# A change to a kernel

A Trainium2 kernel in raw Bass. Each change is traced through the code before it is run; then its result is given, and at the end why.

## The inputs

From the reference program:

~~~python
D_MODEL = 1024
BATCH = 1
SEQ = 512
DEPTH = 2
DEC_BATCH = 8
DEC_SEQ = 4
PAST_LEN = 2048
PAGE_SIZE = 128
H_A = 4
DK_A = 64
DV_A = 128
GATE_RANK = 16
GATE_TAU = 16.0
CHUNK = 64
H_B = 8
P_B = 64
N_B = 64
G_B = 2
CONV_W = 4
D_B = H_B * P_B
CONV_DIM = D_B + 2 * G_B * N_B
POOL_WINDOWS = (2, 4, 8, 16)
POOL_GROUP = 128
D_C = len(POOL_WINDOWS) * POOL_GROUP
POOL_BUF = max(POOL_WINDOWS) - 1
H_D = 8
HD_D = 64
D_D = H_D * HD_D
MOBA_BLOCK = 256
MOBA_TOPK = 3
MOBA_QBLOCK = 32
ROT_DIM = HD_D // 4
ROPE_THETA = 500000.0
N_GROUPS = 4
EXP_PER_GROUP = 8
TOP_FINE = 2
D_EXPERT = 256
D_AB_OUT = H_A * DV_A + D_B
D_CD_OUT = D_C + D_D
DN_ALPHA = (2 * DEPTH) ** 0.25
DN_BETA = (8 * DEPTH) ** -0.25
LN_EPS = 1e-5
RMS_EPS = 1e-6
kernel_name = 'hybrid_gla_ssd_pool_moba_hmoe_step'
~~~

The reference program's inputs, by name, type and shape:

~~~text
x_prompt: float32 [1, 512, 1024]
x_sample: float32 [8, 4, 1024]
state_gla: float32 [8, 4, 64, 128]
state_ssm: float32 [8, 8, 64, 64]
state_conv: float32 [8, 3, 768]
state_pool: float32 [8, 15, 512]
cache_k: float32 [160, 128, 8, 64]
cache_v: float32 [160, 128, 8, 64]
page_table: int32 [8, 16]
ab_w_in: float32 [1024, 2840]
ab_w_gate2: float32 [16, 256]
ab_b_gate: float32 [256]
ab_gla_norm: float32 [128]
ab_conv_w: float32 [4, 768]
ab_conv_b: float32 [768]
ab_dt_bias: float32 [8]
ab_a_log: float32 [8]
ab_d_skip: float32 [8]
ab_ssm_norm: float32 [512]
ab_w_out: float32 [1024, 1024]
cd_w_in: float32 [1024, 2048]
cd_w_pool: float32 [4, 128, 128]
cd_pool_scale: float32 [512]
cd_w_out: float32 [1024, 1024]
moe_w_coarse: float32 [2, 1024, 4]
moe_b_coarse: float32 [2, 4]
moe_w_fine: float32 [2, 4, 1024, 8]
moe_b_fine: float32 [2, 4, 8]
moe_w_gate_up: float32 [2, 4, 8, 1024, 512]
moe_w_down: float32 [2, 4, 8, 256, 1024]
ln_g: float32 [2, 2, 1024]
ln_b: float32 [2, 2, 1024]
~~~

## The kernel

This version passes the check below. Parts that the changes do not touch are left out, as marked.

~~~python
from contextlib import ExitStack
import numpy as np
import concourse.bass as bass
from concourse import mybir
F32 = mybir.dt.float32
I32 = mybir.dt.int32
ALU = mybir.AluOpType
ACT = mybir.ActivationFunctionType
AX = mybir.AxisListType
D = 1024
KD = D // 128
SEQ, NB, NS = 512, 8, 4
NTOK = SEQ + NB * NS
TILES = [(t, 128) for t in range(4)] + [(4, NB * NS)]
# ... lines 15 to 18 left out
PAST, PAGE, NPG = 2048, 128, 16
# ... lines 20 to 22 left out
NE, SLOT, DE = 32, 64, 256
# ... lines 24 to 27 left out
def places():
# ... lines 29 to 32 left out
    at = np.zeros(SLOT, int)
    at[partition] = rank
    return np.concatenate([at, at + SLOT])
def constants():
# ... lines 37 to 54 left out
    for g, w in enumerate(WINDOWS):
# ... lines 56 to 80 left out
    at, cols, out = 0, {}, []
    for name, a in parts.items():
        a = np.asarray(a, np.float32).reshape(128, -1)
        cols[name] = (at, at + a.shape[1])
        at += a.shape[1]
# ... lines 86 to 90 left out
    def add(self, ins):
        ins.then_inc(self.sem, 1)
        self.n += 1
    def wait(self):
        self.eng.wait_ge(self.sem, self.n)
    def step(self, ins):
        self.add(ins)
        self.wait()
# ... lines 99 to 103 left out
    def sb(self, name, shape, dt=F32):
        return self.enter_context(self.nc.sbuf_tensor(f"{self.name}_{name}", shape, dt))
# ... lines 106 to 115 left out
def tok0(t):
    return 128 * t
# ... lines 118 to 140 left out
def load_rows(sp, y, y_dram, y_in, tiles):
    for t, P in tiles:
        for k in range(2):
            row = ROWS * k + tok0(t)
# ... lines 145 to 147 left out
    for t, P in ORDER[1:]:
        pool.wait_ge(y_in[t], 32)
        nc.gpsimd.tensor_tensor(y[t][:P, 0, :], y[t][:P, 0, :], y[t][:P, 1, :], ALU.add).then_inc(paired, 1)
def final_stage(nc, name, C, X, xT, y_dram, E, out):
    with Scope(nc, name) as s:
# ... lines 153 to 163 left out
        def parts(i):
            return (slice(0, D // 2), slice(D // 2, D)) if i == 4 else (slice(0, D),)
        @block.sync
        def _(sp):
            load_rows(sp, y, y_dram, y_in, ORDER[2:])
            done = 0
            for i, (t, P) in enumerate(ORDER):
                dst = out[0][0, tok0(t):tok0(t) + P, :] if t < 4 else out[1].rearrange("b s d -> (b s) d")
# ... lines 172 to 180 left out
        def _(pe):
            pe.wait_ge(line_in, 32)
            for a, (dst, out_sem) in enumerate(((g, g_out), (b, b_out))):
# ... lines 184 to 271 left out
def mixer_ab(nc, A, C, consts, X, xT, pages, kpages, row, wide, back, ahead):
    HALF = NTOK // 2
    with Scope(nc, "ab") as s:
        w = [x[:, :].rearrange("p (k n) -> p k n", k=KD) for x in wide] + [s.sb("w2", [128, KD, 512])]
        I = MixerInputs(A, s)
# ... lines 277 to 279 left out
        xbcC, Cz = s.sb("xbcC", [128, 6, NTOK]), s.sb("Cz", [128, 2, NTOK])
        gT, ends = s.sb("gT", [128, NTOK]), s.sb("ends", [128, 6, 3 + NB * 3])
        las, lam, lams = s.sb("las", [128, 5, 8]), s.sb("lam", [128, 4, 2, 8]), s.sb("lams", [32, NB, 8])
        vS, zS, rS = (s.sb(x, [32, 512]) for x in ("vS", "zS", "rS"))
        v2 = [s.sb(f"v{i}", [128, 512]) for i in range(2)]
        eb, enb, esuf = s.sb("eb", [128, 2, 128]), s.sb("enb", [128, 2, 128]), s.sb("esuf", [128, 256])
        Qz, kd, kend = s.sb("Qz", [128, 2, 2, 128]), s.sb("kd", [128, 2, 128]), s.sb("kend", [128, 256])
        ecum, el, elh = [s.sb(f"ecum{i}", [128, 16]) for i in range(2)], s.sb("el", [128, 64]), s.sb("elh", [128, 8, 4])
# ... lines 288 to 294 stand in the diff
        z20, r20, yo0 = s.sb("z0", [128, 512]), s.sb("r0", [128, 512]), s.sb("yo0", [128, 1024])
        spare = X[:, :, :].rearrange("p t n -> p (t n)")
        G0 = spare[:, 0:2048].rearrange("p (f b n) -> p f b n", f=2, b=NB)
        S0 = spare[:, 2048:4096].rearrange("p (b n) -> p b n", b=NB)
# ... lines 299 to 307 left out
        BT = xbcC[:, 4, :]
        pa, pb, pr1 = ahead
        px, pr0, pc, p6, p7 = (s.ps(f"{i}") for i in range(5))
        ps = [pa, pb, px, pr0, pr1, pc, p6, p7]
        (summed, by_act, by_dve, dv, ac, gd_in, small_in, const_in, table_in, state_in, norm_in, heads_exp, convolved,
         ends_in, log_in, soft_in, silu_x) = (s.sem(x) for x in (
             "summed", "by_act", "by_dve", "dve_steps", "act_steps", "gates_in", "small_in", "consts_in", "table_in",
             "states_in", "norms_in", "heads_exp", "convolved", "ends_ready", "log_ready", "soft_ready", "silu_x"))
        (based, rowed, crossed, sums_out, exps, later_in, decayed, carried, wexp, weighed, att, masked, upd, states, outs, y_out, o_out,
         o_sq, gated, y_sq, root, final, zmask, old_used, added, new_g, new_s) = (s.sem(x) for x in (
             "based", "rowed", "crossed", "sums_out", "exps", "later_in", "decayed", "carried", "wexp", "weighed", "att", "masked",
             "updated", "states", "outs", "y_out", "o_out", "o_squared", "gated", "y_squared", "root", "final",
# ... lines 320 to 335 left out
        NO = {n: i for i, n in enumerate(NAMES)}
        def bank(n):
            i = NO[n]
            return ps[i % 8] if i < len(FIRST) else ps[6 + (i - len(FIRST)) % 2]
# ... lines 340 to 342 left out
        def ready(eng, n):
            eng.wait_ge(summed, NO[n] + 1)
        def tile(i):
            t, P = TILES[SEQNO[i]]
            return t, P, slice(tok0(t), tok0(t) + P)
        block = s.block()
        @block.sync
        def _(sp):
# ... lines 351 to 353 left out
            for j, (a, b) in enumerate(zip(STARTS, STARTS[1:])):
# ... lines 355 to 387 left out
            for h, n in enumerate(("v3", "z3")):
# ... lines 389 to 397 left out
        def _(pe):
            mm = nc.tensor.matmul
            def begin(n):
                i = NO[n]
                if i < len(FIRST):
                    if i >= 8:
                        copied(pe, NAMES[i - 8])
                elif i < len(FIRST) + 2:
                    b = 6 + i - len(FIRST)
                    copied(pe, NAMES[max(m for m in range(len(FIRST)) if m % 8 == b)])
                else:
                    copied(pe, NAMES[i - 2])
                return bank(n)
            def opening():
                gates = [begin(f"g{h}") for h in range(2)]
                firsts = [(begin(f"x{f}{h}"), f, slice(HALF * h, HALF * h + HALF)) for f in range(2) for h in range(2)]
                def gate_four(k0):
                    for h in range(2):
                        for k in range(k0, k0 + 4):
                            q = k % 4
                            last = mm(gates[h][32 * q:32 * q + 32, 0:HALF], I.wgd[:, k, :], xT[:, k, HALF * h:HALF * h + HALF],
                                      start=(k < 4), stop=(k >= 4), tile_position=(0, 32 * q), skip_group_check=True)
                        if k0 == 4:
                            last.then_inc(summed, 1)
                for k in range(KD):
# ... lines 423 to 429 left out
                    for out, f, half in firsts:
                        last = mm(out[:, 0:HALF], w[0][:, k, 128 * f:128 * f + 128], xT[:, k, half], start=(k == 0),
                                  stop=(k == KD - 1))
                        if k == KD - 1:
                            last.then_inc(summed, 1)
            def feature(n, i, c0):
                for h in range(2):
                    out = begin(f"{n}{h}")
                    for k in range(KD):
                        last = mm(out[:, 0:HALF], w[i][:, k, c0:c0 + 128], xT[:, k, HALF * h:HALF * h + HALF],
                                  start=(k == 0), stop=(k == KD - 1))
                    last.then_inc(summed, 1)
            def logits():
                copied(pe, "g1")
                pe.wait_ge(small_in, 16 * 7)
# ... lines 445 to 455 stand in the diff
                    for q in range(4):
                        last = mm(out[32 * q:32 * q + 32, :], xT[:, 2 * q + k2, 512:544], w[i][:, 2 * q + k2, :],
                                  start=(k2 == 0), stop=(k2 == 1), tile_position=(0, 32 * q))
                last.then_inc(summed, 1)
            def sample_sum(x, i):
                out = begin(f"{x}S")
                copied(pe, f"{x}Sp")
                mm(out[0:32, :], C("sum4"), part[i][:, :], start=True, stop=True).then_inc(summed, 1)
            def base(i):
                t, P, tk = tile(i)
                m = "p" if t < 4 else "s"
                tri, suf = C("tri_" + m)[:P, :P], C("suf_" + m)[:P, :P]
# ... lines 468 to 477 left out
                for f in range(2):
                    mm(pa[:, f * 128:f * 128 + P], soft[:P, t, f * 128:(f + 1) * 128], tri, start=True, stop=True)
                mm(pa[:P, 256:512], suf, soft[:P, t, 0:256], start=True, stop=True)
                mm(pb[:P, 0:8], tri, las[:P, t, :], start=True, stop=True)
                mm(pb[:P, 8:16], suf, las[:P, t, :], start=True, stop=True)
                n = 16 if t < 4 else 64
                sums = (lam[:, t, :, :] if t < 4 else lams[:, :, :]).rearrange("p c h -> p (c h)")
                mm(pb[:, 16:16 + n], C("ones")[:P, :], sums, start=True, stop=True)
                for f in range(2):
                    nc.tensor.transpose(pb[:P, 80 + f * 128:80 + (f + 1) * 128], kT[:, f, tk], C("ident"))
                nc.tensor.transpose(pb[:P, 336:464], BT[:, tk], C("ident"))
# ... lines 489 to 493 left out
                for f in range(4):
                    last = nc.tensor.transpose(px[:P, f * 128:(f + 1) * 128], xbcC[:, f, tk], C("ident"))
                last.then_inc(based, 1)
            def rows(i):
                t, P, tk = tile(i)
                m = "p" if t < 4 else "s"
# ... lines 500 to 505 stand in the diff
                last.then_inc(rowed, 1)
                for g in range(2):
                    last = mm(pc[:P, g * 128:g * 128 + P], BT[:, tk], Cz[:, g, tk], start=True, stop=True)
                last.then_inc(crossed, 1)
# ... lines 510 to 516 stand in the diff
            def update(i):
                t = SEQNO[i]
                vv = v2[t % 2]
# ... lines 520 to 534 stand in the diff
                pe.wait_ge(masked, i + 1)
                pe.wait_ge(weighed, i + 1)
                pe.wait_ge(carried, i + 1)
                copied(pe, f"v{t}" if t < 4 else "vS")
# ... lines 539 to 546 stand in the diff
                    for b in range(NB):
                        for h in range(4):
                            mm(pr1[32 * h:32 * h + 32, 0:128], Qm[:, 2 * (h % 2) + h // 2, b, :], G0[:, h // 2, b, :],
                               start=(b == 0), stop=(b == NB - 1), tile_position=(0, 32 * h))
                    for b in range(NB):
                        for q in range(4):
                            last = mm(pr0[32 * q:32 * q + 32, 0:128], Cm[:, q // 2, b, :],
                                      S0[:, b, (q % 2) * 128:(q % 2) * 128 + 128],
                                      start=(b == 0), stop=(b == NB - 1), tile_position=(0, 32 * q))
# ... lines 556 to 571 stand in the diff
                for n, out in enumerate((pa, pb, px, pc)):
                    f, q = n // 2, n % 2
                    for b in range(4):
                        for hh in range(2):
                            h = 2 * f + hh
                            last = mm(out[64 * hh:64 * hh + 64, b * 128:(b + 1) * 128],
# ... lines 578 to 583 stand in the diff
                        pe.wait_ge(new_g, 1)
                    for b in range(2):
                        for g in range(2):
                            last = mm(out[64 * g:64 * g + 64, b * 256:(b + 1) * 256],
                                      btokm[:, 2 * n + b, g * 64:(g + 1) * 64], xdd[0:32, g * 256:(g + 1) * 256],
                                      start=True, stop=True)
                    last.then_inc(upd, 1)
            def flip(i):
                t, P, tk = tile(i)
                pe.wait_ge(final, i + 1)
                for h in range(2):
                    out = begin(f"f{t}{h}")
# ... lines 596 to 598 left out
                    last.then_inc(summed, 1)
# ... lines 600 to 613 left out
            rows_of("v", 0, 0)
# ... lines 615 to 620 left out
            sample_sum("r", 0)
            rows_of("z", 0, 1)
            attend(0)
# ... lines 624 to 631 stand in the diff
                rows(i)
                if i == 1:
                    rows_of("r", 1, 2)
                elif i == 2:
                    rows_of("v", 2, 0)
                elif i == 3:
                    rows_of("r", 2, 2)
                else:
                    rows_of("z", 3, 1)
                attend(i)
                update(i)
                if i == 2:
                    rows_of("z", 2, 1)
                elif i == 3:
                    rows_of("v", 3, 0)
                elif i == 4:
                    rows_of("r", 3, 2)
                flip(i - 1)
                outputs(i)
            for h in range(2):
                pe.wait_ge(out_in[h], 16)
                pe.wait_ge(states, 7 + h)
                copied(pe, f"f4{h}")
                sum_in_quarters(nc, (pa, pb)[h], 512, lambda k: xT[:, k, 512:544], lambda k: w[h][:, k, :])\
                    .then_inc(projected, 1)
            pe.wait_ge(masked, 5)
            for h in range(2):
                copied(pe, f"f0{h}")
            for k in range(KD):
                last = mm(pr1[:, :], xT[:, k, 0:128], w[0][:, k, :], start=(k == 0), stop=(k == KD - 1))
            last.then_inc(projected, 1)
            flip(4)
        @block.scalar
        def _(act):
            go, c = nc.scalar.activation, Count(act, ac)
            def half_of(n, dst, scale=1.0):
                ready(act, n)
                go(dst, bank(n)[:, 0:HALF], ACT.Copy, scale=scale).then_inc(by_act, 1)
            def activate(f):
                act.wait_ge(convolved, f + 1)
                if f < 5:
                    go(xbcC[:, f, :], xbcC[:, f, :], ACT.Silu).then_inc(silu_x, 1)
                else:
                    for g in range(2):
                        r = slice(64 * g, 64 * g + 64)
                        go(Cz[r, g, :], xbcC[r, 5, :], ACT.Silu).then_inc(silu_x, 1)
            def logs():
                copied(act, "L4")
                c.step(go(soft[:, :, :], logit[:, :, :], ACT.Abs))
                c.step(go(soft[:, :, :], soft[:, :, :], ACT.Exp, scale=-1.0))
                go(soft[:, :, :], soft[:, :, :], ACT.Ln, bias=1.0).then_inc(log_in, 1)
            def silu_rows(n, dst, after=None):
# ... lines 684 to 687 left out
                go(dst[:, :], bank(n)[:P, :], ACT.Silu).then_inc(by_act, 1)
            def decays(i):
                t, P, tk = tile(i)
                act.wait_ge(based, i + 1)
                b = pa[:, 0:256].rearrange("p (f n) -> p f n", f=2)[:, :, :P]
                go(ecum[i % 2][:P, :], pb[:P, 0:16], ACT.Exp)
                n = 16 if t < 4 else 64
                go(el[:, 0:n], pb[:, 16:16 + n], ACT.Exp).then_inc(sums_out, 1)
                go(eb[:, :, :P], b, ACT.Exp)
# ... lines 697 to 702 stand in the diff
                last.then_inc(wexp, 1)
            def square_o(i):
                t, P, tk = tile(i)
# ... lines 706 to 709 left out
                for h in range(4):
                    src = yo[i % 2][:P, h * 128:(h + 1) * 128] if t == 4 else px[:P, h * 128:(h + 1) * 128]
                    last = go(sq[:P, h * 128:(h + 1) * 128], src, ACT.Square, scale=128 ** -0.5,
                              accum_out=ms[:P, t, h:h + 1])
                last.then_inc(o_sq, 1)
            def square_y(i):
# ... lines 716 to 718 left out
                c.step(go(sq[:P, :], yo[i % 2][:P, 512:1024], ACT.Square, scale=512 ** -0.5, accum_out=ms[:P, t, 4:5]))
                go(ms[:P, t, :], ms[:P, t, :], ACT.Sqrt, bias=eps[:P, :]).then_inc(root, 1)
            def turned(i):
                t, P, tk = tile(i)
                ready(act, f"f{t}0")
                go(xT[:, 0:4, tk], bank(f"f{t}0")[:, :4 * P].rearrange("p (c n) -> p c n", c=4), ACT.Copy).then_inc(by_act, 1)
# ... lines 725 to 727 left out
            go(I.heads[:, 0:8], I.heads[:, 0:8], ACT.Exp).then_inc(heads_exp, 1)
# ... lines 729 to 767 left out
        def _(dve):
            c, V = Count(dve, dv), nc.vector
            def rest_of(n, dst, sample, scale=1.0):
                ready(dve, n)
                p = bank(n)
# ... lines 773 to 792 left out
            def copy(n, dst):
                ready(dve, n)
                P = dst.shape[0]
                V.tensor_copy(dst[:, :], bank(n)[:P, :]).then_inc(by_dve, 1)
            def decay(i):
# ... lines 798 to 800 left out
                c.add(V.tensor_copy(xs[:P, :], px[:P, :]))
# ... lines 802 to 804 left out
                c.add(V.tensor_tensor(heads(xdt), heads(xs), dt, ALU.mult))
                dve.wait_ge(exps, i + 1)
                for hh in range(2):
                    r = slice(64 * hh, 64 * hh + 64)
                    V.tensor_tensor(Qz[r, hh, :, :P], qT[r, :, tk], eb[r, :, :P], ALU.mult)
                V.tensor_tensor(kd[:, :, :P], kT[:, :, tk], enb[:, :, :P], ALU.mult).then_inc(decayed, 1)
                c.add(V.tensor_tensor(kend[:P, :], pb[:P, 80:336], esuf[:P, :], ALU.mult))
                c.step(V.tensor_copy(btok[:P, :], pb[:P, 336:464]))
                c.add(V.tensor_tensor(heads(xdd), heads(xdt), ecum[i % 2][:P, 8:16].unsqueeze(2).to_broadcast([P, 8, 64]),
# ... lines 814 to 817 left out
                                        .rearrange("p (c h) -> p c h", h=8)[:, :, 4 * g:4 * g + 4]))
                V.tensor_tensor(heads(skip[i % 2]), heads(xs),
                                I.heads[:P, 8:16].unsqueeze(2).to_broadcast([P, 8, 64]), ALU.mult).then_inc(carried, 1)
            def suffixes(i):
# ... lines 822 to 840 stand in the diff
            def mask(i):
                t, P, tk = tile(i)
                dve.wait_ge(att, i + 1)
                V.tensor_tensor(At[:P, :, :P], pr1[:P, :].rearrange("p (h n) -> p h n", h=4)[:, :, :P],
                                C("tri_p" if t < 4 else "tri_s")[:P, :P].unsqueeze(1).to_broadcast([P, 4, P]),
                                ALU.mult).then_inc(masked, 1)
            def advance(i):
                t = SEQNO[i]
                for cc in range(2):
                    ch, pu = 2 * t + cc, (pa, pb)[cc]
                    old, new = ch % 3, (ch + 1) % 3
                    dve.wait_ge(upd, 8 + ch + 1)
                    c.step(V.tensor_tensor(Ss[:, new, :].rearrange("p (h d) -> p h d", h=4),
                                           Ss[:, old, :].rearrange("p (h d) -> p h d", h=4),
                                           elh[:, cc, :].unsqueeze(2).to_broadcast([128, 4, 64]), ALU.mult))
                    c.add(V.tensor_tensor(Ss[:, new, :], Ss[:, new, :], pu[:, 256:512], ALU.add))
                    for f in range(2):
                        col = slice(f * 128, f * 128 + 128)
                        last = V.scalar_tensor_tensor(out=Sg[:, new, col], in0=Sg[:, old, col],
                                                      scalar=eb[:, f, 64 * cc + 63:64 * cc + 64], in1=pu[:, col],
# ... lines 861 to 863 left out
            def leave(i):
# ... lines 865 to 867 left out
                if t < 4:
                    c.step(V.tensor_tensor(y.rearrange("p (h d) -> p h d", h=8), pr0[:P, :].rearrange("p (h d) -> p h d", h=8),
                                           ecum[i % 2][:P, 0:8].unsqueeze(2).to_broadcast([P, 8, 64]), ALU.mult))
                else:
                    for q in range(4):
                        c.add(V.tensor_tensor(y[:, 128 * q:128 * q + 128].rearrange("p (h d) -> p h d", h=2),
# ... lines 874 to 880 stand in the diff
                    V.tensor_tensor(o, px[:P, :], r2[t % 2][:P, :], ALU.mult).then_inc(o_out, 1)
                else:
                    c.step(V.tensor_copy(o, px[:P, :]))
                    for h in range(4):
                        oh = o[:, 128 * h:128 * h + 128]
                        last = V.tensor_tensor(oh, oh, pr1[32 * h:32 * h + 32, 0:128], ALU.add)
                    last.then_inc(o_out, 1)
            def gate(i):
                t, P, tk = tile(i)
                y = yo[i % 2][:P, 512:1024]
                dve.wait_ge(y_out, i + 1)
# ... lines 892 to 911 left out
            def turned(i):
                t, P, tk = tile(i)
                ready(dve, f"f{t}1")
                V.tensor_copy(xT[:, 4:8, tk], bank(f"f{t}1")[:, :4 * P].rearrange("p (c n) -> p c n", c=4)).then_inc(by_dve, 1)
            for z in (xbcP[:, :, 0:3], logit[:, 4, :], Cz[:, :, :], Qz[:, :, :, :], Sg[:, 0, :], Ss[:, 0, :]):
# ... lines 917 to 919 left out
            for h in range(2):
                ready(dve, f"g{h}")
                V.tensor_copy(gT[:, HALF * h:HALF * h + HALF], bank(f"g{h}")[:, 0:HALF]).then_inc(by_dve, 1)
# ... lines 923 to 927 left out
            for t, P in TILES:
                ready(dve, f"L{t}")
                p = bank(f"L{t}")
# ... lines 931 to 934 left out
            rest_of("x21", xbcP[:, 2, 3 + HALF:515], xbcS[:, 2, :, 3:7])
            convolve(2)
            rest_of("x31", xbcP[:, 3, 3 + HALF:515], xbcS[:, 3, :, 3:7])
# ... lines 938 to 943 stand in the diff
            c.step(V.scalar_tensor_tensor(out=las[:, :, :], in0=soft[:, :, 256:264], scalar=-1.0,
                                          in1=I.heads[:, 0:8].unsqueeze(1).to_broadcast([128, 5, 8]),
                                          op0=ALU.mult, op1=ALU.mult))
            for cc in range(2):
                c.add(V.tensor_scalar(lam[:, :, cc, :], las[:, 0:4, :], C("cmask")[:, cc:cc + 1], None, ALU.mult))
            c.wait()
            V.tensor_tensor(lams[:, :, :], las[0:32, 4, :].unsqueeze(1).to_broadcast([32, NB, 8]),
# ... lines 951 to 962 left out
            for g in range(4):
                r = slice(32 * g, 32 * g + 32)
# ... lines 965 to 982 left out
            c.add(V.tensor_tensor(Qm[:, :, :, :], Qz[:, :, :, :].rearrange("p x f n -> p (x f) n")[:, :, 0:32].unsqueeze(2)
# ... lines 984 to 986 left out
            V.tensor_tensor(Cm[:, :, :, :], Cz[:, :, 512:544].unsqueeze(2).to_broadcast([128, 2, NB, 32]),
# ... lines 988 to 1004 left out
            for n, pu in enumerate((pa, pb, px, pc)):
                dve.wait_ge(upd, n + 1)
# ... lines 1007 to 1009 left out
            for n, pu in enumerate((pr0, pr1, px, pc)):
                dve.wait_ge(upd, 4 + n + 1)
# ... lines 1012 to 1033 left out
            for h in range(2):
                dve.wait_ge(projected, h + 1)
                for q in range(4):
                    x = X[0:32, 4, 512 * h + 128 * q:512 * h + 128 * q + 128]
                    V.scalar_tensor_tensor(out=x, in0=x, scalar=ALPHA, in1=(pa, pb)[h][32 * q:32 * q + 32, 0:128],
# ... lines 1039 to 1050 left out
class Experts:
# ... lines 1052 to 1073 left out
    def load_up(self, eng, n, halves=(0, 1)):
        for h in halves:
            part = slice(2048 * h, 2048 * h + 2048)
# ... lines 1077 to 1082 left out
    def reload_up(self, eng, p, half_used, multiplied):
        for h, used in enumerate((half_used, multiplied)):
# ... lines 1085 to 1104 left out
def settle_parts(nc, s, place, C, X, lng, lnb, ln_T, mixT, w_dram, l, w_router, b_router, lg, xT, rows, E, back, done, ahead, first, old=None):
# ... lines 1106 to 1141 left out
    (gb_in, router_in, summed, added, dv, var_in, root, mean_in, normed, final, T_in, T_out, logits, logit_c,
     assigned, ranked, counted, positioned, placed, tiled, ex_in, ex_out, onehots, destined, shared, toks, told, blank, stored, scaled, prepared, prepared_c) = (s.sem(x) for x in (
         "gb_in", "router_in", "summed", "added", "dve_steps", "var_in", "root", "mean_in", "normed", "final",
# ... lines 1145 to 1151 left out
    def sync(sp):
# ... lines 1153 to 1163 left out
        for i, (t, P) in enumerate(ORDER):
            if i == 4:
                sp.wait_ge(summed, 10)
# ... lines 1167 to 1169 left out
            sp.dma_start(rows[tok0(t):tok0(t) + P, :], X[:P, t, :]).then_inc(stored, 16)
# ... lines 1171 to 1181 left out
    def tensor(pe):
        def project(i, h, ks):
# ... lines 1184 to 1186 left out
            if ks[0] == 0:
# ... lines 1188 to 1192 left out
            else:
                for k in ks:
                    last = nc.tensor.matmul(half_bank(i, h)[:P, :], mixT[:, k, tok0(t):tok0(t) + P],
                                            w[h][:, k, :], start=(k == 0), stop=(k == KD - 1))
            if ks[-1] == KD - 1:
                last.then_inc(summed, 1)
# ... lines 1199 to 1211 left out
        def score(i, h):
# ... lines 1213 to 1218 left out
            for k in range(4 * h, 4 * h + 4):
                last = nc.tensor.matmul(pm[i % 2][:P, 0:36], xT[:, k, tok0(t):tok0(t) + P],
# ... lines 1221 to 1228 left out
            last = nc.tensor.matmul(pr[:, 32 * i:32 * i + 32], C("before"), mine,
                                    start=(i == 0), stop=(i == 4), skip_group_check=True)
# ... lines 1231 to 1295 left out
        nc.tensor.matmul(pm[0][:, 0:32], tilesT[:, 0:1].to_broadcast([32, 128]), C("before")[0:32, 0:32],
                         start=True, stop=True)
        nc.tensor.matmul(pm[0][:, 32:64], tilesT[:, 0:1].to_broadcast([32, 128]), C("tri_p")[0:32, 0:32],
# ... lines 1299 to 1313 left out
    def vector(dve):
        c, V = Count(dve, dv), nc.vector
        lt8 = C("lt8").rearrange("p (n m) -> p n m", n=8)
        def add(i, h):
            t, P = ORDER[i]
            x = X[:P, t, 512 * h:512 * h + 512]
            if i == 0 and not old:
                V.bn_stats(st[:P, t, h, :], x).then_inc(added, 1)
                return
            if h == 0:
                dve.wait_ge(x_in[t], 16)
            dve.wait_ge(summed, 2 if old and i == 0 else 2 * i + h + 1)
            sums = [(half_bank(i, h)[:P, :], x)]
            if t == 4:
                sums = [(half_bank(0, h)[32 * q:32 * q + 32, :], x[:, 128 * q:128 * q + 128]) for q in range(4)]
            for f, part in sums:
                if old:
                    last = V.tensor_tensor(part, part, f, ALU.add)
                else:
                    last = V.scalar_tensor_tensor(out=part, in0=part, scalar=ALPHA, in1=f, op0=ALU.mult, op1=ALU.add)
            last.then_inc(added, 1)
            dve.wait_ge(added, 2 * i + h + 1)
            c.add(V.bn_stats(st[:P, t, h, :], x))
# ... lines 1337 to 1493 left out
        c.add(V.scalar_tensor_tensor(out=rr[:, 1, :], in0=rr[:, 0, :], scalar=-128.0, in1=pos[:, :],
                                     op0=ALU.mult, op1=ALU.add))
# ... lines 1496 to 1530 left out
    def scalar(act):
        for i, (t, P) in enumerate(ORDER):
            for h in range(2):
                act.wait_ge(T_in, 2 * i + h + 1)
                nc.scalar.activation(xT[:, 4 * h:4 * h + 4, tok0(t):tok0(t) + P],
# ... lines 1536 to 1551 left out
        nc.scalar.activation(dif[:, :, :], dif[:, :, :], ACT.Exp).then_inc(ex_out, 1)
# ... lines 1553 to 1555 left out
def expert_parts(nc, s, C, X, E, xT, xd, yd, first, px, py, unread, Y, y, y_in, lines, line_in, query):
# ... lines 1557 to 1572 left out
    def gpsimd(pool):
# ... lines 1574 to 1577 left out
        def weights(i):
# ... lines 1579 to 1583 left out
            for dst, src, got in ((wg, E.w_gu, wx), (wd, E.w_dn, wxd)):
                for a in range(2):
                    at = 2 * (i - main) + a
                    nc.gpsimd.indirect_dma_start(out=dst[E.slot(i, a)][:, :], out_offset=None, in_=src,
                                                 in_offset=bass.IndirectOffsetOnAxis(ap=E.widx[:, at:at + 1], axis=0))\
# ... lines 1589 to 1626 left out
        last = (NE - 1 - E.RING) // 2
# ... lines 1628 to 1642 left out
    def tensor(pe):
        def x_T(i):
# ... lines 1645 to 1651 left out
            for j in range(KD):
                last = nc.tensor.transpose(px[j // 4][:, (j % 4) * 128:(j % 4) * 128 + 128], xv[:, j, :], C("ident"))
# ... lines 1654 to 1721 left out
    def copy_x(i, half, eng, sem):
# ... lines 1723 to 1725 left out
        dst, src = xgT[i % 2][:, 4 * half:4 * half + 4, :], px[half][:, :].rearrange("p (j n) -> p j n", j=4)
        ins = nc.scalar.activation(dst, src, ACT.Copy) if half == 0 else nc.vector.tensor_copy(dst, src)
        ins.then_inc(sem, 1)
    def copy_y(i, dve):
        if i >= 2:
            dve.wait_ge(ys[i % 2], 16 * (i // 2))
        for half, done in enumerate((dh, dn)):
            dve.wait_ge(done, i + 1)
            part = slice(512 * half, 512 * half + 512)
# ... lines 1735 to 1795 left out
class FirstPair:
    def __init__(self, nc, se, C, E, xT, pg, ph):
        self.nc, self.C, self.E, self.xT, self.pg, self.ph = nc, C, E, xT, pg, ph
        self.turned, self.x0, self.gh, self.gu, self.sl, self.hr = (se.sem(x) for x in (
            "x_T", "x_first", "gate_up_half", "gate_up", "silu", "hidden"))
    def x_T(self, pe, rows_out, px):
        pe.wait_ge(rows_out, 2)
        xv = self.E.xg[0][:, :].rearrange("r (p j) -> r j p", j=KD)
        for j in range(KD):
            last = self.nc.tensor.transpose(px[j // 4][:, (j % 4) * 128:(j % 4) * 128 + 128], xv[:, j, :], self.C("ident"))
# ... lines 1806 to 1821 left out
def settle_and_experts(nc, l, C, X, lng, lnb, ln_T, mixT, w_dram, w_router, b_router, lg, xT, xd, yd, E, back, done, ahead, old, y, y_in,
                       lines, line_in, query):
    with Scope(nc, f"n{l}0") as s, Scope(nc, f"e{l}") as se:
        room = se.sb("Y", [128, 2 * D])
        at = [0]
        def place(name, shape):
            n = int(np.prod(shape[1:]))
            v = room[0:shape[0], at[0]:at[0] + n]
            at[0] += n
            assert at[0] <= 2 * D
# ... lines 1832 to 1837 left out
        (sync1, pool1, pe1, dve1, act1), px, py, unread = settle_parts(nc, s, place, C, X, lng, lnb, ln_T, mixT, w_dram, l, w_router,
                                                               b_router, lg, xT, xd, E, back, done, ahead, first, old)
        sync2, pool2, pe2, dve2, act2 = expert_parts(nc, se, C, X, E, xT, xd, yd, first, px, py, unread,
# ... lines 1841 to 1862 left out
class PageLoads:
# ... lines 1864 to 1869 left out
    def k_plain(self, sp, n):
        G, pq, slot = n // 4, n % 4, n % 2
        for b in range(2):
            for j in range(4):
                at = (4 * G + b) * NPG + 4 * pq + j
                page = sp.value_load(self.table[0:1, at:at + 1], min_val=0, max_val=self.k_pages.shape[0] - 1)
# ... lines 1876 to 1878 left out
    def k_gather(self, pool, n):
        G, pq, slot = n // 4, n % 4, n % 2
        for b in range(2, 4):
            for j in range(4):
                at = (4 * G + b) * NPG + 4 * pq + j
                pool.indirect_dma_start(out=self.slots[slot][:, b, 512 * j:512 * j + 512], out_offset=None,
                                        in_=self.k_rows,
                                        in_offset=bass.IndirectOffsetOnAxis(ap=self.kpages[:, at:at + 1], axis=0))\
                    .then_inc(self.g_in[slot], 16)
    def v_gather(self, pool, n):
        G, pq, slot = n // 4, n % 4, n % 2
        for b in range(4):
            at = (4 * G + b) * 4 + pq
            pool.indirect_dma_start(out=self.slots[slot][:, b, :], out_offset=None, in_=self.v_rows,
                                    in_offset=bass.IndirectOffsetOnAxis(ap=self.pages[:, at:at + 1], axis=0))\
                .then_inc(self.v_in[slot], 16)
def mixer_cd(nc, A, C, X, xT, pages, kpages, table, wide, jb, y, y_dram, kept, old):
# ... lines 1896 to 1898 left out
    S = [flat[:, 2048 * G:2048 * G + 2048] for G in range(2)]
    Q = flat[:, 4096:5120].rearrange("p (b c n) -> p b c n", b=NB, c=4)
    with Scope(nc, "cd") as s:
# ... lines 1902 to 1928 left out
        P = [s.sb(f"P{i}", [128, 2, 512]) for i in range(2)] + [S[1][:, 0:1024].rearrange("p (h n) -> p h n", h=2)]
# ... lines 1930 to 1943 left out
        (jobs, evicted, rotated, turned, turned_c, q_built, scored, scored_c, soft_in, exps, own_r, own_T, own_c,
         PT_s, PT_c, v_used, summed, O_w, O_T, O_c, windowed, ended, dv) = (s.sem(x) for x in (
             "jobs", "evicted", "rotated", "turned", "turned_copied", "Q_built", "scored", "scores_copied", "softmax_in",
             "exps", "own_ready", "own_T", "own_copied", "PT_ready", "PT_copied", "v_used", "summed", "O_weighted",
# ... lines 1948 to 1955 left out
        turn_of = {("q", t): i for i, t in enumerate(order)} | {("k", t): 5 + i for i, t in enumerate(order)}
        job_of = {(x, t): 6 * n + i for n, x in enumerate("qkv") for i, t in enumerate(["part", 0, 4, 1, 2, 3])}
        rows_of = dict(TILES)
# ... lines 1959 to 1964 left out
        def normal_T(i, k):
            P = ORDER[i][1]
            at = k % 4 * P
# ... lines 1968 to 1973 left out
        def _(sp):
# ... lines 1975 to 1984 left out
            def keep(i):
# ... lines 1986 to 1988 left out
                sp.dma_start(kept[tok0(t):tok0(t) + P, :], X[:P, t, :]).then_inc(stored, 16)
# ... lines 1990 to 2039 left out
        def _(pe):
            def bank(j):
                if j >= 2:
                    pe.wait_ge(evicted, j - 1)
                return jb[j % 2]
# ... lines 2045 to 2155 left out
            def values_own(G):
# ... lines 2157 to 2161 left out
                last.then_inc(summed, 1)
# ... lines 2163 to 2498 left out
        def _(dve):
# ... lines 2500 to 2555 left out
            def outputs(G):
                dve.wait_ge(summed, G + 1)
# ... lines 2558 to 2591 left out
            def p_maxima(i):
                t = i % 4
                two = fg[:, :].rearrange("p (h n) -> p h n", h=2)
# ... lines 2595 to 2736 left out
def build(nc, A, cols, ncols):
# ... lines 2738 to 2747 left out
    with Scope(nc, "top") as S:
        X = S.sb("X", [128, 5, D])
# ... lines 2750 to 2753 left out
        def C(name):
            return consts[:, cols[name][0]:cols[name][1]]
# ... lines 2756 to 2762 left out
        between = [X[:, 2:4, :], X[:, 0:2, :]]
# ... lines 2764 to 2846 left out
~~~

## The check

Each version is built for the chip and then run in the instruction-level simulator with its race detector on. The run must end, and the outputs must be finite and agree with the reference within bounds. A version can fail by a data race, a semaphore race, a deadlock, NaN or inf, wrong values, a read of memory that it has not written, or a refusal by the build. The simulator fills memory that was never written with NaN and refuses most reads of bytes that still belong to an earlier tile. The race detector takes semaphore waits and drains, with what follows from them, as order. Queue order serves between TensorE's matmuls and transposes, except in the row-tile case below; on another engine it does not order a compute instruction's write after an earlier compute instruction's read, whatever the distance. It also counts as data races, when nothing orders them, two engines on one PSUM bank and 32-partition quadrant, reads included; two matmuls from different row tiles of one tiling mode into one bank and quadrant; and two Pool instructions in which different Q7 cores both read or both write the same 16 partitions, the cores being counted from each operand's start partition. A wait on an engine's compute instruction covers its earlier compute instructions. Most reads of SBUF or PSUM bytes last written under another tensor's name are refused, padding included.

## Change 1, to the kernel above

~~~diff
--- before.py
+++ after.py
@@ -288,7 +288,9 @@
         xs, skip = s.sb("xs", [128, 512]), s.sb("skip", [128, 512])
         btok, xdt, xdd = s.sb("btok", [128, 128]), s.sb("xdt", [128, 512]), s.sb("xdd", [128, 512])
         later, W, At = s.sb("later", [128, 8, 128]), s.sb("W", [128, 8, 128]), s.sb("At", [128, 4, 128])
-        CB = s.sb("CB", [128, 2, 128])
+        CB, tri64 = s.sb("CB", [128, 2, 128]), s.sb("tri64", [128, 64])
+        by_head = lambda x: x[:, 0:4, :].rearrange("p a (b n) -> p (a b) n", n=64)
+        laterP, WP, CBP = by_head(later), by_head(W), CB[:, 0, :].rearrange("p (g n) -> p g n", g=2)
         Sg, Ss = s.sb("Sg", [128, 3, 256]), s.sb("Ss", [128, 3, 256])
         ms, eps = s.sb("ms", [128, 5, 5]), s.sb("eps", [128, 1])
         ptab, quads, prow = s.sb("ptab", [128, NB * NPG], I32), s.sb("quads", [128, NB * NPG // 4]), s.sb("prow", [128, NB * NPG])
@@ -445,11 +447,12 @@
                 for t, P in TILES:
                     out = begin(f"L{t}")
                     mm(out[:P, 0:264], gT[:, tok0(t):tok0(t) + P], I.wg2[:, :], start=True, stop=True).then_inc(summed, 1)
-            def rows_of(x, t, i):
-                out = begin(f"{x}{t}")
-                for k in range(KD):
+            def rows_of(x, t, i, ks=range(KD)):
+                out = begin(f"{x}{t}") if ks[0] == 0 else bank(f"{x}{t}")
+                for k in ks:
                     last = mm(out[:, :], xT[:, k, tok0(t):tok0(t) + 128], w[i][:, k, :], start=(k == 0), stop=(k == KD - 1))
-                last.then_inc(summed, 1)
+                if ks[-1] == KD - 1:
+                    last.then_inc(summed, 1)
             def sample_parts(x, i):
                 out = begin(f"{x}Sp")
                 for k2 in range(2):
@@ -500,6 +503,14 @@
                 if i:
                     pe.wait_ge(y_out, i)
                 pe.wait_ge(later_in, i + 1)
+                if t < 4:
+                    mm(pr0[:, :], C("suf_p"), later[:, 0:4, :].rearrange("p a b -> p (a b)"), start=True, stop=True).then_inc(rowed, 1)
+                    for g in range(2):
+                        for c in range(2):
+                            chunk = slice(tok0(t) + 64 * c, tok0(t) + 64 * c + 64)
+                            last = mm(pc[64 * c:64 * c + 64, g * 64:g * 64 + 64], BT[:, chunk], Cz[:, g, chunk], start=True, stop=True)
+                    last.then_inc(crossed, 1)
+                    return
                 for h in range(8):
                     last = mm((pr0, pr1)[h // 4][:P, (h % 4) * P:(h % 4) * P + P], later[:P, h, :P],
                               C("tri_" + m)[:P, :P], start=True, stop=True)
@@ -510,7 +521,8 @@
             def attend(i):
                 t, P, tk = tile(i)
                 pe.wait_ge(decayed, i + 1)
-                pe.wait_ge(wexp, i + 1)
+                if i == 0:
+                    pe.wait_ge(wexp, 1)
                 for h in range(4):
                     last = mm(pr1[:P, h * 128:h * 128 + P], kd[:, h // 2, :P], Qz[:, h % 2, h // 2, :P], start=True, stop=True)
                 last.then_inc(att, 1)
@@ -520,15 +532,17 @@
                 pe.wait_ge(carried, i + 1)
                 pe.wait_ge(exps, i + 1)
                 copied(pe, f"v{t}")
-                for c in range(2):
-                    r, out = slice(64 * c, 64 * c + 64), (pa, pb)[c]
-                    for h in range(4):
+                two = [(slice(64 * c, 64 * c + 64), (pa, pb)[c]) for c in range(2)]
+                for h in range(4):
+                    for r, out in two:
                         mm(out[64 * (h % 2):64 * (h % 2) + 64, (h // 2) * 128:(h // 2) * 128 + 128],
                            kend[r, h * 64:(h + 1) * 64], vv[r, h * 128:(h + 1) * 128], start=True, stop=True)
-                    for g in range(2):
+                for g in range(2):
+                    for r, out in two:
                         last = mm(out[64 * g:64 * g + 64, 256:512], btok[r, g * 64:(g + 1) * 64],
                                   xdd[r, g * 256:(g + 1) * 256], start=True, stop=True)
-                    last.then_inc(upd, 1)
+                        if g == 1:
+                            last.then_inc(upd, 1)
             def outputs(i):
                 t, P, tk = tile(i)
                 vv = v2[t % 2] if t < 4 else vS
@@ -539,8 +553,14 @@
                 for h in range(4):
                     mm(px[:P, h * 128:(h + 1) * 128], At[:P, h, :P], vv[:P, h * 128:(h + 1) * 128], start=(h == 0),
                        stop=(t == 4), skip_group_check=True)
-                for h in range(8):
-                    mm(pc[:P, h * 64:(h + 1) * 64], W[:P, h, :P], xdt[:P, h * 64:(h + 1) * 64], start=True, stop=True)
+                if t < 4:
+                    for h in range(8):
+                        for c in range(2):
+                            r = slice(64 * c, 64 * c + 64)
+                            mm((pc, pr1)[c][r, h * 64:(h + 1) * 64], WP[r, h, :], xdt[r, h * 64:(h + 1) * 64], start=True, stop=True)
+                else:
+                    for h in range(8):
+                        mm(pc[:P, h * 64:(h + 1) * 64], W[:P, h, :P], xdt[:P, h * 64:(h + 1) * 64], start=True, stop=True)
                 if t == 4:
                     pe.wait_ge(zmask, 1)
                     pe.wait_ge(state_in, 32)
@@ -556,16 +576,17 @@
                     last.then_inc(outs, 1)
                     return
                 pe.wait_ge(states, 2 * t + 1)
-                for c in range(2):
-                    o, at, tc = slice(64 * c, 64 * c + 64), (2 * t + c) % 3, slice(64 * c, 64 * c + 64)
-                    for h in range(4):
-                        mm(px[o, h * 128:(h + 1) * 128], Qz[:, h % 2, h // 2, tc],
+                two = [(c, slice(64 * c, 64 * c + 64), (2 * t + c) % 3) for c in range(2)]
+                for h in range(4):
+                    for c, o, at in two:
+                        mm(px[o, h * 128:(h + 1) * 128], Qz[:, h % 2, h // 2, o],
                            Sg[:, at, (h // 2) * 128:(h // 2) * 128 + 128], start=False, stop=True, skip_group_check=True)
-                    for g in range(2):
+                for g in range(2):
+                    for c, o, at in two:
                         last = mm(pr0[o, g * 256:g * 256 + 256], Cz[:, g, tok0(t) + 64 * c:tok0(t) + 64 * c + 64],
                                   Ss[:, at, :], start=True, stop=True)
                 last.then_inc(outs, 1)
-            def new_gla():
+            def new_gla(between):
                 pe.wait_ge(o_out, 1)
                 pe.wait_ge(y_out, 1)
                 pe.wait_ge(zmask, 2)
@@ -578,6 +599,7 @@
                                       kendm[:, 4 * q + b, h * 64:(h + 1) * 64], vS[:, h * 128:(h + 1) * 128],
                                       start=True, stop=True)
                     last.then_inc(upd, 1)
+                    between(n)
             def new_ssm():
                 for n, out in enumerate((pr0, pr1, px, pc)):
                     if n == 2:
@@ -624,8 +646,7 @@
             rows_of("r", 0, 2)
             outputs(0)
             rows_of("v", 1, 0)
-            new_gla()
-            rows_of("z", 1, 1)
+            new_gla(lambda n: rows_of("z", 1, 1, range(n, n + 1) if n < 3 else range(3, KD)))
             new_ssm()
             for i in range(1, 5):
                 base(i)
@@ -697,6 +718,9 @@
                 go(enb[:, :, :P], b, ACT.Exp, scale=-1.0)
                 go(esuf[:P, :], pa[:P, 256:512], ACT.Exp).then_inc(exps, 1)
                 act.wait_ge(rowed, i + 1)
+                if t < 4:
+                    go(WP, pr0[:, :].rearrange("p (h n) -> p h n", h=8), ACT.Exp).then_inc(wexp, 1)
+                    return
                 for half in range(2):
                     last = go(W[:P, 4 * half:4 * half + 4, :P],
                               (pr0, pr1)[half][:P, 0:4 * P].rearrange("p (h n) -> p h n", h=4), ACT.Exp)
@@ -822,19 +846,24 @@
                 t, P, tk = tile(i)
                 if i:
                     dve.wait_ge(rowed, i)
+                if t < 4:
+                    V.tensor_tensor(laterP, las[:, t, :].unsqueeze(2).to_broadcast([128, 8, 64]),
+                                    tri64[:, :].unsqueeze(1).to_broadcast([128, 8, 64]), ALU.mult).then_inc(later_in, 1)
+                    return
                 V.tensor_tensor(later[:P, :, :P], las[:P, t, :].unsqueeze(2).to_broadcast([P, 8, P]),
-                                C("suf_p" if t < 4 else "suf_s")[:P, :P].unsqueeze(1).to_broadcast([P, 8, P]), ALU.mult)\
+                                C("suf_s")[:P, :P].unsqueeze(1).to_broadcast([P, 8, P]), ALU.mult)\
                  .then_inc(later_in, 1)
             def weigh(i):
                 t, P, tk = tile(i)
+                n = 64 if t < 4 else P
+                cb, at, tri = (CBP, WP, tri64) if t < 4 else (CB, W, C("tri_s"))
                 dve.wait_ge(crossed, i + 1)
-                c.step(V.tensor_tensor(CB[:P, :, :P], pc[:P, 0:256].rearrange("p (g n) -> p g n", g=2)[:, :, :P],
-                                       C("tri_p" if t < 4 else "tri_s")[:P, :P].unsqueeze(1).to_broadcast([P, 2, P]),
-                                       ALU.mult))
+                c.step(V.tensor_tensor(cb[:P, :, :n], pc[:P, 0:(128 if t < 4 else 256)].rearrange("p (g n) -> p g n", g=2)[:, :, :n],
+                                       tri[:P, :n].unsqueeze(1).to_broadcast([P, 2, n]), ALU.mult))
                 dve.wait_ge(wexp, i + 1)
                 for g in range(2):
-                    last = V.tensor_tensor(W[:P, 4 * g:4 * g + 4, :P], W[:P, 4 * g:4 * g + 4, :P],
-                                           CB[:P, g, :P].unsqueeze(1).to_broadcast([P, 4, P]), ALU.mult)
+                    last = V.tensor_tensor(at[:P, 4 * g:4 * g + 4, :n], at[:P, 4 * g:4 * g + 4, :n],
+                                           cb[:P, g, :n].unsqueeze(1).to_broadcast([P, 4, n]), ALU.mult)
                 last.then_inc(weighed, 1)
                 if i < 4:
                     suffixes(i + 1)
@@ -874,7 +903,13 @@
                                               pr0[32 * q:32 * q + 32, 0:128].rearrange("p (h d) -> p h d", h=2),
                                               ecum[i % 2][:P, 2 * q:2 * q + 2].unsqueeze(2).to_broadcast([P, 2, 64]), ALU.mult))
                     c.wait()
-                V.tensor_tensor(y, y, pc[:P, :], ALU.add).then_inc(y_out, 1)
+                if t < 4:
+                    for cc, local in enumerate((pc, pr1)):
+                        r = slice(64 * cc, 64 * cc + 64)
+                        last = V.tensor_tensor(y[r, :], y[r, :], local[r, :], ALU.add)
+                    last.then_inc(y_out, 1)
+                else:
+                    V.tensor_tensor(y, y, pc[:P, :], ALU.add).then_inc(y_out, 1)
                 if t < 4:
                     copied(dve, f"r{t}")
                     dve.wait_ge(o_sq, i + 1)
@@ -938,6 +973,9 @@
             dve.wait_ge(log_in, 1)
             dve.wait_ge(heads_exp, 1)
             dve.wait_ge(const_in, 16)
+            for cc in range(2):
+                r = slice(64 * cc, 64 * cc + 64)
+                c.add(V.tensor_copy(tri64[r, :], C("tri_p")[r, r]))
             c.step(V.scalar_tensor_tensor(out=soft[:, :, :], in0=logit[:, :, :], scalar=0.0, in1=soft[:, :, :],
                                           op0=ALU.max, op1=ALU.add))
             c.add(V.tensor_scalar(soft[:, :, 0:256], soft[:, :, 0:256], -1.0 / 16, None, ALU.mult))
~~~

### Trace

1. The hunks in order.
 - Allocations: `tri64` [128, 64], and views `laterP`, `WP` (first four planes of `later` and `W` as 8 heads by 64) and `CBP` ([128, 2, 64] in `CB`).
 - `rows_of` takes a range `ks`; `begin` only at k=0, `summed` only at k=7.
 - `rows`: for t<4 one matmul into `pr0`, four into `pc`; `pr1` is no longer written.
 - `attend`: the wait on `wexp` stays only for i=0.
 - `update`: the chunks alternate between `pa` and `pb`.
 - `outputs`: for t<4 the local product goes to `pc` rows 0-63 and `pr1` rows 64-127; the state products alternate.
 - `new_gla(between)`: z1 is spread over the four trips.
 - ACT `decays`: one Exp from `pr0` to `WP`. DVE `suffixes` and `weigh` use the compact views. `leave` adds `pc` and `pr1` by halves. `tri64` is filled from `tri_p`.

2. Tile order. `new_gla` and `new_ssm` follow `outputs(0)`, and `update` starts at i=1. Thus i=0 is t=4, and i=1..4 are t=0..3. This matches `states, 2 * t + 1` and the last `rows_of("r", 3, 2)` at i=4.

3. Is the compact row sum the same number? Before: out[j, n] = sum over p of las[p]·suf[p, j]·tri[p, n]. Now: out[j, (h, n)] = sum over p of suf[p, j]·las[p, h]·tri64[p, n]. With `tri64[r, :] = tri_p[r, r]`, p in chunk c carries the triangle of its own chunk. The constants' lines are left out, but the passing code carries state per 64-token chunk and masks local products with `tri_p`, so the constants have to be block diagonal. For j=70, n=10 the sum runs over p=71..74, the old column 74. Operands are [128, 128] and [128, 512] fp32, one 2 KiB bank. The values agree.

4. `CBP` and `WP`. `pc[64*c:64*c+64, g*64:...]` holds B·C for keys and queries of chunk c; `weigh` reads `pc[:P, 0:128]` as (g, n), multiplies by `tri64`, then multiplies four heads per g. In `outputs`, `WP[r, h, :]` is [64, 64] against `xdt[r, 64 columns]`, giving queries of chunk c on partitions r. That is the right place, and each half is then added to `y[r, :]`.

5. First writes. `tri64` is written by two `c.add` copies; the following `c.step` waits for the count including them, long before `weigh(1)`. The first reader is `suffixes(1)` inside `weigh(0)`, after that step. Both halves are written, so nothing unwritten is read.

6. `later`, `W`, `CB` reuse. `suffixes(i)` waits `rowed, i`, so `rows(i-1)` has read `later`. ACT writes `WP` after `rowed, i+1`, and `rows(i)` waited `y_out, i`, which follows `outs` of i-1. `CB` is rewritten after `crossed, i+1`, behind the same `y_out`. These orders hold through semaphores, as a same-engine write after read requires here.

7. Row tiles. Do the interleaved K=64 matmuls put two row tiles into one bank and quadrant? In `update` chunk 0 (rows 0-63) goes to `pa` and chunk 1 (rows 64-127) to `pb`. In `outputs` c=0 goes to `pc`, c=1 to `pr1`. The state products use all 128 rows. No bank is shared between row tiles, which the Trainium skill's PSUM page names as the collision. In `update` the `upd` increments stay on g=1 of each chunk, in order, and matmuls complete in program order by the TensorE page, so each covers its chunk.

8. `pr0`. `rows(i)` waits `y_out, i`, hence the last reader is done. ACT's Exp reads it; `outputs(i)` overwrites it after `weighed, i+1`, and DVE gave that after `wexp, i+1`. Closed.

9. `pr1` inside the loop. At i=0 `rows` writes it and ACT reads it, and the kept `wexp, 1` covers `attend(0)`. At i=2 `attend(2)` overwrites what `leave(1)` read; `rows(2)` waited `y_out, 2`, whose increment is on the last add, the `pr1` one. `outputs(2)` writes `pr1` after `masked, 3`, so `mask(2)` has read it. For i=1, the sample state reads of `pr1` precede those of `px` on DVE, and `base(1)` overwrites `px` before `attend(1)`; its waits are partly left out.

10. z1 in `new_gla`: trips use k=0, 1, 2, then 3..7. `begin` occurs once, with bank 6 or 7, while the trips write `pa, pb, px, pc`. `start` is at k=0 and `stop` at k=7, and `summed` rises once in the same name order. Sound.

11. `pr1` after the loop. What other writer does this bank have? The tail reads `pe.wait_ge(masked, 5)`, then `copied(pe, f"f0{h}")`, then `mm(pr1[:, :], xT[:, k, 0:128], w[0][:, k, :], ...)`. `masked, 5` freed the bank when `mask(4)` was its last reader. Now `leave(4)` reads `pr1[64:128]` after `outs` reaches 5, signalling `y_out` 5. Does PE wait for that before the tail matmul? Its waits after `outputs(4)` are:
 - `out_in[h], 16`: loads of `w[0]` and `w[1]`, last used by v3 and z3 before `outputs(4)`.
 - `states, 7` and `states, 8`: from `advance(4)`. `outputs(4)` itself needs 7, and 8 is the second trip of the same call, so both precede `leave(4)` on DVE.
 - `copied f40, f41`: the sample tile's flips, done at i=1.
 - `masked, 5`: before `outputs(4)` even writes `pr1`.
 - `copied f00, f01`: flipped at i=2, with their banks 6 and 7 reused before i=4 ends.
 None follows `leave(4)`. `flip(4)`, which waits `final, 5`, is issued only after this matmul.

12. Could something unseen order it? Part of the sync block that feeds `out_in` is left out; its weight loads need only PE's last uses of `w[0]` and `w[1]`, and a wait on `y_out` 5 there would have had no reason before. The printed PE stream has no such wait. PE thus runs from `outputs(4)` through the `pa` and `pb` projections into `pr1`, while DVE still has to multiply `pr0` by `ecum` and add `pc` and then `pr1`. It is a write after read across engines on one bank, and on quadrants 2 and 3 also a bank conflict.

13. Weighing. Arithmetic, first writes, row tiles and in-loop reuse of `pr1` all hold. The tail write to `pr1` has lost its protection because the reader moved from `mask(4)` to `leave(4)`. The race detector goes by semaphore order, so it should report this on any timing. The forecast is a data race on `pr1`; the remaining doubt is the left-out load waits.

Verdict before the run: it fails with a data race (chance of passing: 9 in 100).

### Result

The version failed with a data race.

~~~text
PsumBankConflict: PSUM bank conflict (core 0): PE WRITE(ahead0_psum_2) and the earlier DVE READ(ahead0_psum_2) both use PSUM bank 2, partitions 64-95, and nothing orders them: the earlier instruction is DVE instruction #304 and engine PE is only synchronized with DVE instructions through #300.
Prior Instruction I-1786 : DVE TensorTensor out=[dt.float32@ab_yo0_set+66048:[[1024, 64], [1, 512]]] in=[dt.float32@ab_yo0_set+66048:[[1024, 64], [1, 512]], dt.float32@ahead0_psum_2_set+32768:[[512, 64], [1, 512]]] op=AluOpType.add  update:S[ab_y_out]++1
Current Instruction I-1073 :  PE Matmult wait:S[ab_by_dve]>=26 out=[dt.float32@ahead0_psum_2_set:[[512, 128], [1, 512]]] in=[dt.float32@top_wide0_set:[[4096, 128], [1, 512]], dt.float32@top_xT_set:[[4352, 128], [1, 128]]] start_tensor_calc=True stop_tensor_calc=False tile_size=(128, 128) tile_position=(0, 0) 
~~~

## Trying a fix

Step 11 already found this fault. The message's DVE read, on partitions 64-95 of `ahead0_psum_2`, is the `pr1` addition of `leave(4)`; the PE write is the tail matmul. PE is synchronized only through DVE instruction #300, short of #304. The tail must wait for the fifth `y_out`.

~~~diff
--- before.py
+++ after.py
@@ -676,5 +676,5 @@
                 sum_in_quarters(nc, (pa, pb)[h], 512, lambda k: xT[:, k, 512:544], lambda k: w[h][:, k, :])\
                     .then_inc(projected, 1)
-            pe.wait_ge(masked, 5)
+            pe.wait_ge(y_out, 5)
             for h in range(2):
                 copied(pe, f"f0{h}")
~~~

The fifth `y_out` comes from the last `pr1` addition, so waiting for it orders the reported read before the write. `outputs(4)` already waited for the fifth `masked`, so dropping that later wait loses nothing. `leave(4)` needs `outs`, issued earlier by PE, and not the third `projected`, so a deadlock is unlikely. No count or allocation changes. The remaining risk is a second race in left-out lines that this first report hid. Chance of passing: 89 in 100.

The patched version passed the check.

The run confirms that the wait orders the reported pair and that no further fault shows in the check; the patched version was not run on a chip. It cures the fault and gives up the overlap of the tail `pr1` projection with the `y` additions of `leave(4)`. "The tail must wait for the fifth `y_out`" is too strong: the fifth `o_out`, signalled later in `leave(4)`, would order the pair too.

## Why change 1 failed

The deciding rule is in the check's terms and on the Trainium skill's PSUM page: two engines on one bank and quadrant need an order. Before the change `masked, 5` gave it, since `mask(4)` was the last reader of `pr1`. That page measures a TensorE write against a VectorE read raising `PSUM_COLLISION` with wrong data, and a late read would also see the projection. A chip is exposed whenever the timing overlaps; not run.

The trace in hindsight. Step 11 decided it, and step 7 holds. Step 8 gives a reason that fails for i=1: `new_ssm` writes `pr0` after `y_out` has reached 1, and DVE reads it after that, so `y_out, 1` in `rows(1)` does not cover that reader. The order has to come from other waits, partly left out, and the patched version supports it. The result settles step 12's doubt: no left-out wait orders the pair. Step 9's order for i=1 rested partly on left-out lines of `base`; the patched version supports it too.

To carry over. When a change gives a PSUM bank a later reader, find every later writer of that bank, the tail after the loop included, and check that the waits before it, directly or through what follows from them, cover the new last reader rather than only the old one.
